# A change to a kernel

A Trainium2 kernel in raw Bass. Each change is traced through the code before it is run; then its result is given, and at the end why.

## The inputs

From the reference program:

~~~python
D_MODEL = 2048
BATCH = 1
SEQ = 256
DEPTH = 1
GRID_W = 64
D_ATTN = D_MODEL // 2
HEAD_DIM = 128
N_ATTN_HEADS = D_ATTN // HEAD_DIM
WIN_R = 8
WIN_C = 16
D_REC = D_MODEL - D_ATTN
REC_BLOCKS = 8
REC_BLOCK_W = D_REC // REC_BLOCKS
CONV_W = 4
C_RG = 8.0
D_IN_PROJ = 3 * D_ATTN + 2 * D_REC
D_FF = -(-8 * D_MODEL // (3 * 256)) * 256
D_PLE = 256
EPS = 1e-6
NEG_INF = -1e9
A_HEADS = D_MODEL // (2 * HEAD_DIM)
A_WIDTH = A_HEADS * HEAD_DIM
DILATED_PAIRS = ((128, 1), (512, 4), (2048, 16))
BLK = 128
ROPE_THETA = 500000.0
A_ROT_DIM = HEAD_DIM // 4
B_HEADS = D_MODEL // (2 * HEAD_DIM)
MLA_Q_RANK = D_MODEL // 4
MLA_KV_RANK = D_MODEL // 4
MLA_NOPE = 128
MLA_ROPE = 64
MLA_V = 128
B_WIDTH = B_HEADS * MLA_V
MIX_WIDTH = A_WIDTH + B_WIDTH
IN_SPLITS = [A_WIDTH, 2 * A_WIDTH, 3 * A_WIDTH, 3 * A_WIDTH + MLA_Q_RANK,
             3 * A_WIDTH + MLA_Q_RANK + MLA_KV_RANK]
IN_COLS = 3 * A_WIDTH + MLA_Q_RANK + MLA_KV_RANK + MLA_ROPE
PEER_HEADS = 8
PEER_N_KEYS = 128
def setup_inputs(seed=0):
    out = dict(first_inputs(seed))
    for name, value in second_inputs(seed + 1).items():
        if name != "x":
            out[name + "_2"] = value
    return out
def setup_inputs(seed=0):
    import zlib
    import numpy as np
    out = dict(_drawn_inputs(seed))
    spreads = {}
    factors = {'b_rg_a': 8.0, 'b_rg_i': 6.383, 'g_ple_pre': 3.607}
    for name, (base, spread) in spreads.items():
        noise = np.random.default_rng([zlib.crc32(name.encode()), seed]).standard_normal(out[name].shape)
        drawn = base * np.exp(spread * noise) if base else spread * noise
        out[name] = __import__('jax').numpy.asarray(drawn.astype(out[name].dtype))
    for name, factor in factors.items():
        out[name] = (out[name] * factor).astype(out[name].dtype)
    return out
~~~

## The kernel

This version passes the check below. Parts that the changes do not touch are left out, as marked.

~~~python
from contextlib import ExitStack, contextmanager
import numpy as np
import concourse.bass as bass
from concourse import mybir
ALU = mybir.AluOpType
ACT = mybir.ActivationFunctionType
AXX = mybir.AxisListType.X
F32 = mybir.dt.float32
F32R = mybir.dt.float32r
I32 = mybir.dt.int32
U32 = mybir.dt.uint32
P = 128
S = 256
T = S // P
D = 2048
# ... lines 16 to 24 left out
KF = FF // P
# ... lines 26 to 41 left out
BAND = 512
CH = 2048
SLOTS = 8
DOWN = KF
# ... lines 46 to 48 left out
ADA_EARLY = 1
ADA_DOWN = ADA_EARLY + KF // 4
ADA_FFN = ADA_DOWN + 7
# ... lines 52 to 61 left out
def down_ada_ends(g):
    return next(m for m in range(DOWN) if (g - ADA_DOWN + 1) * KD <= down_ada(m).stop)
# ... lines 64 to 91 left out
def build_program(nc, io):
    PLAN, N_CHUNKS = stream_plan()
    with ExitStack() as ctx:
# ... lines 95 to 101 left out
        def sem(name):
            if name not in sems:
                sems[name] = ctx.enter_context(nc.semaphore(name))
            return sems[name]
        ring = sb("ring", [P, SLOTS * CH])
        resid = sb("resid", [P, T, D])
        nat = sb("nat", [P, T, D])
# ... lines 109 to 122 left out
        st = sb("st", [P, 32])
        stats = sb("stats", [P, T, 4, 6])
        mv = sb("mv", [P, T, 2])
# ... lines 126 to 130 left out
        bank = [ctx.enter_context(nc.psum_tensor(f"bank{i}", [P, BAND], F32)) for i in range(8)]
# ... lines 132 to 239 left out
        ple_dram = nc.dram_tensor("ple_dram", [P, T * D], F32).ap()
        gelu_dram = nc.dram_tensor("gelu_dram", [P, NEB * S], F32).ap()
        mod_dram = nc.dram_tensor("mod_dram", [6, D], F32).ap()
# ... lines 243 to 245 left out
        for n in ("x_in", "cols_in", "consts_in", "bias_in", "rg_in", "bias_masked", "dve_step", "act_step",
                  "pool_step", "ones_set", "rms_in", "root_out", "hn_ready", "xr_padded",
                  "conv_done", "gates", "gates_taken", "gates_ready", "rec_b2", "rec_root",
                  "rec_scan", "rec_sum", "rec_sq", "row_in", "ssq_in", "resid_piece", "silu_done",
                  "ada_used", "ada_rounded", "ada_sum", "ada_rowsum", "mod_ready", "mod_b_in", "mod_out",
# ... lines 251 to 254 left out
                  "topk_exp_in", "topk_exp_out", "modc_ready", "softplus_in", "softplus_exp",
                  "hid_hi", "hid_ready", "chosen", "gate_summed", "dots_summed", "x_normed",
                  "pproj_in", "pproj_in2", "ple_copied", "ple_stored", "heads_summed", "rec_hi_out",
# ... lines 258 to 264 stand in the diff
        SPLIT_DOWN = SPLIT_GU + 2 * KF
        SPLIT_PG = SPLIT_DOWN + DOWN
        SPLIT_P2 = SPLIT_PG + 16
        SPLIT_PQ, SPLIT_EXP = SPLIT_P2 + P2_N, SPLIT_P2 + P2_N + 16
        assert SPLIT_EXP == N_CHUNKS and SPLIT_P2 == PLAN["lat"]["chunk"]
# ... lines 270 to 272 left out
        def wait_multiplied(eng, phase, j, it=0, per=0):
# ... lines 274 to 280 left out
        def ada_bank(g):
            return bank[0 if isinstance(g, int) and ADA_DOWN - 1 <= g < ADA_DOWN + 3 else 4]
        def wait_bank(pe, phase, o, it=0, per=0):
# ... lines 284 to 286 left out
        def loop(eng, n):
            return eng.Fori(0, n)
        class Steps:
# ... lines 290 to 301 left out
            def loop(self, n, per):
                with self.eng.Fori(0, n) as it:
                    start, self.off = self.n, it * per
                    yield it
                    assert self.n == start + per, (self.n - start, per)
                self.off = 0
                self.n = start + n * per
# ... lines 309 to 423 left out
        class PacedDVE:
# ... lines 425 to 468 left out
            def low(self, h):
# ... lines 470 to 479 left out
                v.scalar_tensor_tensor(out=self.lo[:, h, :], in0=bank[7][:, 0:S],
                                       scalar=self.gain_of(h), in1=self.hi[:, h, :].bitcast(F32), op0=ALU.mult,
                                       op1=ALU.subtract).then_inc(sem(f"{kind}_lo"), 1)
# ... lines 483 to 520 left out
        def mod_hi(a, steps, name, k, hi):
            ps = bank[4 + k % 4][:, 0:S]
            a.wait_ge(sem("x_turned"), TURN_AT[name] + k + 1)
            if k % 2:
                if k >= 2:
                    a.wait_ge(sem("x_lo_out"), TURN_AT[name] + k - 1)
# ... lines 527 to 531 left out
        def mod_lo(v, steps, name, k, hi, lo):
            v.wait_ge(sem("x_hi_out"), TURN_AT[name] + k + 1)
            if k % 2 == 0:
                if k >= 2:
                    v.wait_ge(sem("x_lo_out"), TURN_AT[name] + k - 1)
                steps.link(v.tensor_scalar(pT[:, 0, :], bank[4 + k % 4][:, 0:S], modc[:, 0, k:k + 1], modc[:, 1, k:k + 1],
                                           ALU.mult, ALU.add))
            v.tensor_tensor(lo[:, k, :], pT[:, k % 2, :], hi[:, k, :].bitcast(F32), ALU.subtract).then_inc(
                sem("x_lo_out"), 1)
        def split_turn_lo(v, name, n, hi, lo, scale):
            for k in range(n):
                v.wait_ge(sem("x_hi_out"), TURN_AT[name] + k + 1)
                v.scalar_tensor_tensor(out=lo[:, k, :], in0=bank[4 + k % 4][:, 0:S], scalar=scale(k),
                                       in1=hi[:, k, :].bitcast(F32), op0=ALU.mult, op1=ALU.subtract).then_inc(
                    sem("x_lo_out"), 1)
            v.wait_ge(sem("x_lo_out"), TURN_AT[name] + n)
        @block.sync
        def _(sp_):
# ... lines 550 to 590 left out
            def gateup_round(it, loads):
                for j in range(8):
                    if j < loads:
                        sp_.wait_ge(multiplied, SPLIT_GU + j + 1 + 8 * it)
# ... lines 595 to 632 left out
            sp_.dma_start(mod_rows_u[0:1, :], io["b_ada"][:, G2 * D:(G2 + 1) * D]).then_inc(sem("mod_u_in"), 16)
# ... lines 634 to 640 left out
            sp_.wait_ge(sem("mod_ready"), ADA_G)
# ... lines 642 to 645 left out
            for n in range(2 * T):
                ts, cs = slice(n // 2 * P, (n // 2 + 1) * P), slice(n % 2 * D // 2, (n % 2 + 1) * D // 2)
                sp_.wait_ge(sem("out_ready"), n + 1)
                sp_.dma_start(io["out"][0, ts, cs], resid[:, n // 2, cs]).then_inc(sem("out_done"), 16)
            sp_.wait_ge(sem("out_done"), 16 * 2 * T)
        @block.tensor
        def _(pe):
# ... lines 653 to 677 left out
            for k in range(KD):
                ks = slice(k * P, (k + 1) * P)
                pe.wait_ge(sem("x_lo_out"), TURN_AT["n1"] + k + 1)
# ... lines 681 to 744 left out
            def ada_sum(g, hi=ada_hi, lo=ada_lo):
                pe.wait_ge(sem("ada_sum"), g + 1)
                pe.matmul(ada_bank(g)[:, 0:ADA_W], ones_r, hi, start=True, stop=False)
                pe.matmul(ada_bank(g)[:, 0:ADA_W], ones_r, lo, start=False, stop=True).then_inc(sem("ada_rowsum"), 1)
# ... lines 749 to 758 left out
            for n in range(N_IN + 13, N_IN + 16):
                m = wout_chunk(n, (0,))
                if n % 2:
# ... lines 762 to 769 stand in the diff
            def gateup_round(it, first=False):
                for j in range(8):
                    if j == 1:
                        ada_sum(ADA_EARLY - 1 + it)
# ... lines 774 to 777 left out
                    pe.wait_ge(sem("hi_ready" if high_first else "lo_ready"), SPLIT_GU + j + 1 + 8 * it)
                    wait_bank(pe, "gateup", j, it, 8)
                    if high_first:
# ... lines 781 to 783 left out
                        wait_lo(pe, SPLIT_GU + j)
# ... lines 785 to 789 left out
                    for k in range(KD):
                        ks = slice(k * P, (k + 1) * P)
                        if first and j == 0:
                            pe.wait_ge(sem("x_lo_out"), TURN_AT["h3"] + k + 1)
# ... lines 794 to 801 left out
            pe.wait_ge(sem("mod_ready"), ADA_DOWN - 1)
            def down_chunk(m, halves=range(T), between=None):
                half, q, c = m // (2 * HID_Q), m // 2 % HID_Q, 2 * (m // (2 * HID_Q)) + m % 2
                high_first = m == DOWN - 1 and 0 in halves
                if 0 in halves:
                    pe.wait_ge(sem("hi_ready" if high_first else "lo_ready"), SPLIT_DOWN + m + 1)
                    pe.wait_ge(sem("hid_ready"), half * HID_Q + q + 1)
                    if q == 0 and half:
                        pe.wait_ge(sem("mod_ready"), ADA_DOWN + 3)
# ... lines 811 to 815 left out
                for k in range(4):
                    if k == 2 and between:
                        between()
                    ks = slice(k * BAND, (k + 1) * BAND)
                    for t in halves:
                        ts = slice(t * P, (t + 1) * P)
# ... lines 822 to 825 left out
            def down_sums(m):
                if m == 2:
                    pe.wait_ge(taken, out_no("down", 0))
                    ada_sum(ADA_DOWN - 1)
                for g in range(ADA_DOWN, ADA_FFN - 1):
                    if m == down_ada_ends(g):
                        if g >= ADA_DOWN + 3:
                            pe.wait_ge(taken, out_no("down", 4))
                        ada_sum(g)
            for m in range(DOWN - 3):
                down_chunk(m, between=lambda: down_sums(m)).then_inc(multiplied, 1)
            for m in range(DOWN - 3, DOWN):
                i = down_chunk(m, (0,))
                if m >= DOWN - 2:
                    i.then_inc(sem("down_half"), 1)
# ... lines 841 to 849 stand in the diff
                    m = pe.transpose(bank[4 + k % 4][:, t * P:(t + 1) * P], resid[:, t, k * P:(k + 1) * P], ident[:, :])
                m.then_inc(sem("x_turned"), 1)
            def n4_next(k):
                pe.wait_ge(sem("x_lo_out"), TURN_AT["n4"] + k + 1)
# ... lines 854 to 867 left out
                                    of_half(n4_lo, 4 * q), q == 0, q == 3, halves,
                                    each=(lambda k: n4_next(4 * q + k)) if c == 0 else None)
            for k in range(4):
# ... lines 871 to 876 stand in the diff
                    ada_sum(ADA_FFN)
# ... lines 878 to 886 stand in the diff
            def x2_next(k):
                pe.wait_ge(sem("x_lo_out"), TURN_AT["n5"] + k + 1)
                if k + 4 < KD:
                    x2_turn(k + 4)
            def x2_chunk(i, phase, j, each=None, between=None):
                c, q = j // 4, j % 4
                wait_lo(pe, SPLIT_P2 + i)
                if q == 0:
                    wait_bank(pe, phase, 2 * c + 1)
                moving_chunk(SPLIT_P2 + i, lambda t: out_bank(phase, 2 * c + t), of_half(x2_hi, 4 * q),
                             of_half(x2_lo, 4 * q), q == 0, q == 3, between=between, each=each).then_inc(multiplied, 1)
            def lat_turn(k):
                pe.wait_ge(sem("lat_ready"), 1 + k // KL)
                if k >= 4:
                    pe.wait_ge(sem("x_lo_out"), TURN_AT["n6"] + k - 3)
# ... lines 902 to 904 left out
            def head_turn(e):
                turned, tv, ta = turn_sems("tq")
                if e == 0:
                    pe.wait_ge(sem("x_lo_out"), TURN_AT["n6"] + 2 * KL)
# ... lines 909 to 948 left out
            def lat_tokens(i, o, k0, between=None, each=None):
                wait_lo(pe, SPLIT_P2 + i)
# ... lines 951 to 1016 left out
            def kr_turn():
                pe.wait_ge(sem("kr_summed"), 1)
                pe.wait_ge(sem("x_lo_out"), TURN_AT["n6"] + 2 * KL)
                for t in range(T):
                    m = pe.transpose(bank[4][:, t * 64:(t + 1) * 64], krT[:, t * P:(t + 1) * P], ident[0:64, 0:64])
                m.then_inc(sem("kr_turned"), 1)
# ... lines 1023 to 1030 left out
            pe.wait_ge(sem("x_lo_out"), TURN_AT["n6"] + 2 * KL)
# ... lines 1032 to 1042 left out
            def wo_a_chunk(j):
                c, q = j // 2, j % 2
                wait_lo(pe, SPLIT_P2 + OA_AT + j)
# ... lines 1046 to 1054 left out
            def wo_b_chunk(b, halves=range(T), between=None):
                c, q = OB_ORDER[b]
                if 0 in halves:
                    wait_lo(pe, SPLIT_P2 + OB_AT + b)
# ... lines 1059 to 1088 left out
            for it in range(2):
# ... lines 1090 to 1096 left out
                for j in range(8):
# ... lines 1098 to 1108 left out
                    for k in range(KD):
# ... lines 1110 to 1114 left out
                        if n == SPLIT_PQ:
                            pe.wait_ge(sem("x_lo_out"), TURN_AT["h2"] + k + 1)
# ... lines 1117 to 1150 left out
            pe.wait_ge(sem("mod_ready"), ADA_G)
            def values_of_block(j, it, start=False, stop=False):
# ... lines 1153 to 1155 left out
                for t in reversed(range(T)):
                    if start and t == 0:
                        pe.wait_ge(sem("gelu_done"), NEB)
                    for c in range(D // BAND):
                        ts = slice((j % 2) * S + t * P, (j % 2) * S + (t + 1) * P)
                        cs = slice(c * BAND, (c + 1) * BAND)
# ... lines 1162 to 1170 left out
            for t in range(T):
                for j in range(NEB - PARTS, NEB):
# ... lines 1173 to 1176 left out
                    for c in range(D // BAND):
                        ts = slice((j % 2) * S + t * P, (j % 2) * S + (t + 1) * P)
                        cs = slice(c * BAND, (c + 1) * BAND)
# ... lines 1180 to 1185 left out
        def _(a):
# ... lines 1187 to 1204 left out
            def upper_in(n):
                a.wait_ge(raw_loaded[n % RAW], 16 * (n // RAW + 1))
                if n >= PARTS:
                    a.wait_ge(multiplied, n - PARTS + 1)
                a.activation(ffn_hi[n % PARTS], ffn_raw[n % RAW], ACT.Copy).then_inc(sem("hi_ready"), 1)
            def ada_upper(g, acc=ada_acc, hi=ada_hi):
                a.wait_ge(sem("ada_used"), ADA_SLOTS + KD * g + KD)
                a.wait_ge(sem("ada_rowsum"), g + 1)
                a.activation(hi, acc, ACT.Copy).then_inc(sem("ada_rounded"), 1)
# ... lines 1214 to 1218 left out
            a.activation(resid[:, 1, :], nat[:, 1, :], ACT.Square, accum_out=st[:, 1:2]).then_inc(sem("x_normed"), 1)
# ... lines 1220 to 1332 left out
            for i in range(4, 13):
# ... lines 1334 to 1339 left out
                upper_in(N_IN + 3 + i)
                if i == 10:
                    ada_upper(0)
            def mixed_squares(n, t, c):
                a.wait_ge(sem("mixed_piece"), n + 1)
                a.activation(bank[5][:, :], mixed1[:, t, c * BAND:(c + 1) * BAND], ACT.Square,
                             accum_out=ssq[:, t, c:c + 1]).then_inc(sem("mixed_sq"), 1)
                a.wait_ge(sem("mixed_sq"), n + 1)
# ... lines 1348 to 1350 left out
            def resid_squares(n0, halves=range(T), junk=bank[6][:, :]):
                for t in halves:
                    for c in range(4):
                        a.wait_ge(sem("resid_piece"), n0 + t * 4 + c + 1)
                        if n0 + t + c:
                            a.wait_ge(sem("ssq_in"), n0 + t * 4 + c)
# ... lines 1357 to 1362 stand in the diff
                root(t, 2 + t, 1)
                resid_squares(0, (t,))
                root(t, 2 + t, 1)
# ... lines 1366 to 1373 stand in the diff
                wait_multiplied(a, "gateup", j - PARTS, it, 8)
                a.activation(ffn_hi[j % PARTS], ffn_raw[j % RAW], ACT.Copy).then_inc(sem("hi_ready"), 1)
            def gated(it, uppers):
                for j in range(4):
# ... lines 1378 to 1381 left out
                    for c in (2 * j, 2 * j + 1):
                        if c == 7:
                            ada_upper(ADA_EARLY + it)
# ... lines 1385 to 1399 left out
            with loop(a, KF // 4 - 1) as it:
# ... lines 1401 to 1408 left out
            for m in range(4, DOWN):
                if m % 2 == 0 and 2 <= m // 2 < 2 * HID_Q:
                    hidden_hi(m // 2)
# ... lines 1412 to 1418 stand in the diff
                a.wait_ge(raw_loaded[j % RAW], 16 * ((SPLIT_PG + j) // RAW + 1))
                wait_multiplied(a, "pgate", j - PARTS)
                a.activation(ffn_hi[j % PARTS], ffn_raw[j % RAW], ACT.Copy).then_inc(sem("hi_ready"), 1)
            def down_squares(t):
                for c in (2, 3):
                    if t == 0:
                        a.wait_ge(sem("down_half"), c - 1)
                    else:
                        wait_multiplied(a, "down", DOWN - 4 + c)
# ... lines 1428 to 1452 left out
                    n4_upper(4 * q + k)
            pgate_upper(4)
# ... lines 1455 to 1460 stand in the diff
                elif t == 0:
                    a.wait_ge(sem("pgate_half"), 1)
# ... lines 1463 to 1466 left out
            for j in range(4, 16):
# ... lines 1468 to 1474 left out
                if j == 13:
                    ada_upper(ADA_FFN)
            def n5_half(t, first, last):
                a.wait_ge(sem("root_taken"), 5 + t)
                a.activation(nat[:, t, first:last], resid[:, t, first:last], ACT.Identity, scale=st[:, 16 + t:17 + t],
                             bias=st[:, 26 + t:27 + t]).then_inc(sem("hn_ready"), 1)
# ... lines 1481 to 1483 left out
            upper_in(SPLIT_P2)
# ... lines 1485 to 1489 left out
            root(0, 2, 1)
            root(1, 3, 1)
# ... lines 1492 to 1505 stand in the diff
                    wait_multiplied(a, "lat", 4 * c + 3)
                    ps = out_bank("lat", 2 * c + t)
# ... lines 1508 to 1537 left out
            for i in range(4, P2_N - 3):
# ... lines 1539 to 1555 left out
                if i == 16:
                    a.wait_ge(sem("kr_turned"), 1)
                    a.activation(rot[:, :, 8 * 64:9 * 64], bank[4][:, 0:T * 64].rearrange("p (t c) -> p t c", t=T),
                                 ACT.Copy).then_inc(sem("kr_out"), 1)
# ... lines 1560 to 1598 left out
            a.activation(nat[:, 0, :], resid[:, 0, :], ACT.Square, bias=st[:, 29:30], accum_out=st[:, 31:32]).then_inc(
# ... lines 1600 to 1691 left out
        def _(v):
# ... lines 1693 to 1731 left out
            def lower_in(n, part=None):
                v.wait_ge(sem("hi_ready"), n + 1)
                cs = slice(0, CH) if part is None else slice(part * CH // 2, (part + 1) * CH // 2)
                i = v.tensor_tensor(raw_lo[n % RAW][:, cs], ffn_raw[n % RAW][:, cs], ffn_hi[n % PARTS][:, cs].bitcast(F32),
                                    ALU.subtract)
                if part == 0:
                    mark(i)
                else:
                    i.then_inc(sem("lo_ready"), 1)
# ... lines 1741 to 1743 left out
            for k in range(KD):
                v.wait_ge(sem("x_hi_out"), TURN_AT["n1"] + k + 1)
                v.scalar_tensor_tensor(out=x1_lo[:, k, :], in0=bank[4 + k % 4][:, 0:S], scalar=x_gain(k),
                                       in1=x1_hi[:, k, :].bitcast(F32), op0=ALU.mult, op1=ALU.subtract).then_inc(
                    sem("x_lo_out"), 1)
# ... lines 1749 to 1856 left out
            for b in range(RB):
# ... lines 1858 to 1860 left out
                v.scalar_tensor_tensor(out=rec1_lo[:, b, :], in0=recH[:, b * S:(b + 1) * S], scalar=gain("g_rec_out")(b),
                                       in1=rec1_hi[:, b, :].bitcast(F32), op0=ALU.mult, op1=ALU.subtract).then_inc(
# ... lines 1863 to 1868 left out
            def ada(k, g, ring_=ada_ring, acc=ada_acc):
                s = k % ADA_SLOTS
                v.wait_ge(ada_loaded[s // 2], 16 * (KD // ADA_SLOTS) * g + 16 * (k // ADA_SLOTS + 1))
                if k == 0:
                    if not isinstance(g, int) or g:
                        v.wait_ge(sem("ada_sum"), g)
# ... lines 1875 to 1880 left out
            def ada_end(g, acc=ada_acc, hi=ada_hi, lo=ada_lo):
                v.wait_ge(sem("ada_rounded"), g + 1)
                v.wait_ge(sem("ada_rowsum"), g + 1)
                v.tensor_tensor(lo, acc, hi.bitcast(F32), ALU.subtract).then_inc(sem("ada_sum"), 1)
            def ada_row(g):
                v.wait_ge(sem("ada_rowsum"), g + 2)
                v.wait_ge(sem("mod_b_in"), 16 * g + 16)
                v.tensor_tensor(mod_row[0:1, :], ada_bank(g)[0:1, 0:ADA_W], mod_row[0:1, :], ALU.add).then_inc(
                    sem("mod_ready"), 1)
# ... lines 1890 to 1892 left out
            def mixed_in(n, t, c):
                o = 8 + 2 * c + t
                if t == 0 and c >= 2:
                    v.wait_ge(sem("mixed_half"), c - 1)
                else:
                    wait_multiplied(v, "wout", 9 + 2 * c)
                v.wait_ge(taken, out_no("wout", 8) + n)
                cs = slice(c * BAND, (c + 1) * BAND)
                v.scalar_tensor_tensor(out=mixed1[:, t, cs], in0=wout_bank(o)[:, :], scalar=st[:, 22 + t:23 + t],
# ... lines 1902 to 1907 stand in the diff
                rms_n[0] += 1
                v.tensor_scalar(st[:, t:t + 1], st[:, t:t + 1], 1.0 / D, EPS, ALU.mult, ALU.add).then_inc(sem("rms_in"), 1)
# ... lines 1910 to 1913 left out
            lower_in(N_IN + 8)
            mean_roots(1)
            v.memset(conv_tmp[:, :, :], 0.0).then_inc(sem("zeros_set"), 1)
            lower_in(N_IN + 9)
            some_ada(4)
            lower_in(N_IN + 10)
            some_ada(8)
            lower_in(N_IN + 11)
            some_ada(12)
            lower_in(N_IN + 12)
# ... lines 1924 to 1954 stand in the diff
                ps = out_bank("gateup", c)
                if c % 2 == 0:
# ... lines 1957 to 1965 left out
            def ffn_lower(j, it=0):
                v.wait_ge(sem("hi_ready"), SPLIT_GU + j + 1 + 8 * it)
                v.tensor_tensor(raw_lo[j % RAW], ffn_raw[j % RAW], ffn_hi[j % PARTS].bitcast(F32), ALU.subtract)\
                    .then_inc(sem("lo_ready"), 1)
            def gateup_round(it, first=False, last=False):
                for c in range(8):
# ... lines 1972 to 1976 left out
                    if c == 1:
                        ada_row(ADA_EARLY - 1 + it)
# ... lines 1979 to 1984 left out
                ada_end(ADA_EARLY + it)
            def down_lower(m):
                v.wait_ge(sem("hi_ready"), SPLIT_DOWN + m + 1)
                v.tensor_tensor(raw_lo[m % RAW], ffn_raw[m % RAW], ffn_hi[m % PARTS].bitcast(F32), ALU.subtract)\
                    .then_inc(sem("lo_ready"), 1)
            def hidden_lo(n):
                v.wait_ge(sem("hid_hi"), n + 1)
                v.tensor_tensor(hid_part(n)[:, 1], hid_raw[n % HID_Q], hid_part(n)[:, 0].bitcast(F32),
                                ALU.subtract).then_inc(sem("hid_ready"), 1)
# ... lines 1994 to 1996 left out
            with steps.loop(KF // 4 - 2, 4) as it:
                gateup_round(it + 1)
            gateup_round(KF // 4 - 1, last=True)
            for m in range(3, DOWN):
                if m % 2 == 0 and 2 <= m // 2 < 2 * HID_Q:
                    hidden_lo(m // 2)
                if 2 * HID_Q + 6 <= m < 2 * HID_Q + 10:
                    o = m - 2 * HID_Q - 6
                    cs = slice(o // 2 * BAND, (o // 2 + 1) * BAND)
                    v.wait_ge(taken, out_no("down", o) + 1)
                    v.wait_ge(sem("row_in"), 16 * (T + 3))
                    mark(v.tensor_tensor(nat[:, o % 2, cs], nat[:, o % 2, cs], aux[:, 1, cs], ALU.mult))
                if m == 3:
                    ada_row(ADA_DOWN - 1)
# ... lines 2011 to 2017 stand in the diff
                    if not ended or ADA_DOWN + i // KD == ended[0]:
                        ada(i % KD, ADA_DOWN + i // KD)
                if m < DOWN - 3:
                    down_lower(m)
                for g in ended:
                    ada_end(g)
                    for i in down_ada(m):
                        if ADA_DOWN + i // KD > g:
                            ada(i % KD, ADA_DOWN + i // KD)
            for g in range(ADA_DOWN, ADA_FFN - 1):
                if down_ada_ends(g) + 3 >= DOWN:
                    ada_row(g)
            def pgate_lower(j):
                v.wait_ge(sem("hi_ready"), SPLIT_PG + j + 1)
                v.tensor_tensor(raw_lo[j % RAW], ffn_raw[j % RAW], ffn_hi[j % PARTS].bitcast(F32), ALU.subtract)\
                    .then_inc(sem("lo_ready"), 1)
# ... lines 2034 to 2040 left out
            def down_taken(t, c):
                cs = slice(c * BAND, (c + 1) * BAND)
                v.wait_ge(sem("down_sq"), 2 * t + c - 1)
                v.tensor_tensor(nat[:, t, cs], down_bank(2 * c + t)[:, :], aux[:, 1, cs], ALU.mult).then_inc(taken, 1)
            def add_piece(t, c):
                cs = slice(c * BAND, (c + 1) * BAND)
                v.scalar_tensor_tensor(out=resid[:, t, cs], in0=nat[:, t, cs], scalar=st[:, 16 + t:17 + t],
                                       in1=resid[:, t, cs], op0=ALU.mult, op1=ALU.add).then_inc(sem("resid_piece"), 1)
            def down_scale(t):
# ... lines 2050 to 2052 left out
                one_root(t, D, EPS, st[:, t:t + 1], lambda: down_taken(t, 3))
                v.wait_ge(taken, out_no("down", 6 + 2 * t))
            n4_gain = gain("g_ple_pre")
            def n4_lower(k):
                v.wait_ge(sem("x_hi_out"), TURN_AT["n4"] + k + 1)
# ... lines 2058 to 2068 stand in the diff
            add_piece(1, 0)
            add_piece(1, 1)
            for q in range(4):
# ... lines 2072 to 2075 left out
                pgate_lower(1 + q)
            v.wait_ge(sem("ssq_in"), 16)
            link(v.tensor_copy(st[:, 0:1], st[:, 4:5]))
# ... lines 2079 to 2084 stand in the diff
                v.wait_ge(taken, out_no("pgate", 2 * c + t) + 1)
                link(v.tensor_tensor(nat[:, t, s], nat[:, t, s], ple[:, t, s], ALU.mult))
                link(v.tensor_tensor_reduce(ple[:, t, s], nat[:, t, s], nat[:, t, s], 1.0, 0.0, ALU.mult, ALU.add,
                                            ssq[:, t, c:c + 1]))
            def gated_row(c, t):
                s = slice(c * BAND, (c + 1) * BAND)
                mark(v.tensor_tensor(nat[:, t, s], nat[:, t, s], aux[:, 0, s], ALU.mult))
            for j in range(4, 16):
                if j % 4 == 3:
                    for t in range(T):
                        gated_piece(j // 4 - 1, t)
# ... lines 2096 to 2102 stand in the diff
                    ada(2 * (j - 5), ADA_FFN)
                    ada(2 * (j - 5) + 1, ADA_FFN)
                if j == 13:
                    ada_end(ADA_FFN)
            ada_row(ADA_FFN)
            lower_in(SPLIT_P2)
# ... lines 2109 to 2111 left out
            def joined(t):
                wait()
                link(v.scalar_tensor_tensor(out=resid[:, t, :], in0=nat[:, t, :], scalar=st[:, 16 + t:17 + t],
                                            in1=resid[:, t, :], op0=ALU.mult, op1=ALU.add))
                for c in range(4):
                    mark(v.bn_stats(stats[:, t, c, :], resid[:, t, c * BAND:(c + 1) * BAND]))
                wait()
                link(v.bn_aggr(mv[:, t, :], stats[:, t, :, :].rearrange("p c s -> p (c s)")))
            def normed(t):
                link(v.tensor_scalar(st[:, 26 + t:27 + t], mv[:, t, 0:1], st[:, 16 + t:17 + t], -1.0, ALU.mult, ALU.mult))
                v.memset(mxs[:, 0, 0:1], 0.0).then_inc(sem("root_taken"), 1)
            gated_sum(0)
            one_root(0, D, EPS, st[:, 0:1], lambda: gated_row(3, 0))
            joined(0)
            gated_sum(1)
            one_root(0, 1.0, EPS_LN, mv[:, 0, 1:2],
                     lambda: one_root(1, D, EPS, st[:, 1:2], lambda: gated_row(3, 1)))
            normed(0)
# ... lines 2130 to 2137 stand in the diff
                        mark(v.bn_stats(stats[:, t, c, :], resid[:, t, c * BAND:(c + 1) * BAND]))
                wait()
                for t in range(t0, tn):
                    mark(v.bn_aggr(mv[:, t, :], stats[:, t, :, :].rearrange("p c s -> p (c s)")))
                wait()
                rms_n[0] += 1
                v.tensor_scalar(st[:, 0:2], mv[:, :, 1:2].rearrange("p t o -> p (t o)"), EPS_LN, None, ALU.add)\
# ... lines 2145 to 2147 left out
            def layer_normed(dst, t):
                return v.tensor_scalar(dst[:, t, :], resid[:, t, :], mv[:, t, 0:1], st[:, 16 + t:17 + t],
                                       ALU.subtract, ALU.mult)
            v.wait_ge(sem("modc_ready"), 1)
            for q in range(4):
                for k in range(4 * q, 4 * q + 4):
                    mod_lo(v, steps, "n5", k, x2_hi, x2_lo)
                lower_in(SPLIT_P2 + 1 + q)
# ... lines 2156 to 2172 left out
            def lat_lower(k):
                v.wait_ge(sem("x_hi_out"), TURN_AT["n6"] + k + 1)
                v.scalar_tensor_tensor(out=lat_lo[:, k, :], in0=bank[4 + k % 4][:, 0:S], scalar=lat_gain(k),
                                       in1=lat_hi[:, k, :].bitcast(F32), op0=ALU.mult, op1=ALU.subtract).then_inc(
                    sem("x_lo_out"), 1)
# ... lines 2178 to 2214 left out
            def add_a(c, t):
                cs = slice(c * BAND, (c + 1) * BAND)
# ... lines 2217 to 2221 left out
            def add_b(c, t):
                cs = slice(c * BAND, (c + 1) * BAND)
# ... lines 2224 to 2230 left out
                v.scalar_tensor_tensor(out=nat[:, t, cs], in0=wo_b_bank(c, t)[:, :], scalar=st[:, 22 + t:23 + t],
                                       in1=gain_row[:, cs], op0=ALU.mult, op1=ALU.mult).then_inc(taken, 1)
# ... lines 2233 to 2240 left out
            for i in range(3, P2_N - 3):
# ... lines 2242 to 2247 left out
                if i == 10:
# ... lines 2249 to 2251 left out
                    v.memset(mxs[:, 0, 0:1], 0.0).then_inc(sem("kr_summed"), 1)
                if i == 17:
                    v.wait_ge(sem("kr_out"), 1)
                    v.wait_ge(sem("mod_out"), 16 * ADA_U)
# ... lines 2256 to 2332 left out
            v.tensor_scalar(nat[:, 1, 0:D // 2], resid[:, 1, 0:D // 2], mv[:, 1, 0:1], st[:, 17:18],
                            ALU.subtract, ALU.mult).then_inc(sem("h2_ready"), 1)
# ... lines 2335 to 2356 left out
            def lower(j, it=0):
                v.wait_ge(sem("hi_ready"), SPLIT_EXP + j + 1 + PARTS * it)
                v.tensor_tensor(part_lo[j % PARTS], raw[j % RAW],
                                part_hi[j % PARTS].bitcast(F32), ALU.subtract).then_inc(sem("lo_ready"), 1)
# ... lines 2361 to 2372 left out
            def shifted():
                val4 = tk_val.rearrange("p t h k -> p (t h) k")
                v.tensor_tensor(tk_abf[:, 0].rearrange("p t h k -> p (t h) k"), val4,
                                val4[:, :, 0:1].to_broadcast([P, T * 2, 16]), ALU.subtract).then_inc(
# ... lines 2377 to 2491 left out
            def coefficients_lo(q, it=0):
                v.wait_ge(sem("coef_hi_ready"), q + 1 + PARTS // 2 * it)
                v.tensor_tensor(coef_lo[:, q % 2, :], weight_in[:, q % 2, :], coef_hi[:, q % 2, :].bitcast(F32),
                                ALU.subtract).then_inc(sem("coef_ready"), 1)
            for j in range(WOVEN, NEB):
# ... lines 2497 to 2507 left out
                if i in (KD + 2, 2 * KD + 2, 3 * KD + 2, 4 * KD + 2):
# ... lines 2509 to 2511 left out
                    v.tensor_tensor(mod_rows_u[0:1, at:at + ADA_W], ada_bank(g)[0:1, 0:ADA_W],
                                    mod_rows_u[0:1, at:at + ADA_W], ALU.add).then_inc(sem("mod_ready"), 1)
# ... lines 2514 to 2525 left out
            for t in range(T):
# ... lines 2527 to 2533 left out
                for half in range(2):
                    cs = slice(half * D // 2, (half + 1) * D // 2)
                    v.scalar_tensor_tensor(out=resid[:, t, cs], in0=result[:, t, cs], scalar=st[:, 16 + t:17 + t],
                                           in1=last_rows[2][:, cs], op0=ALU.mult, op1=ALU.add).then_inc(
                        sem("out_ready"), 1)
        @block.gpsimd
        def _(g_):
# ... lines 2541 to 2558 left out
            for half in range(2):
                q = slice(GRID_W * half, GRID_W * (half + 1))
# ... lines 2561 to 2569 left out
            def row_in(dst, name, s, dram=None):
                src = io["rows"][ROW_NAMES.index(name):ROW_NAMES.index(name) + 1, :] if dram is None else dram
                g_.dma_start(dst, src.to_broadcast([P, D])).then_inc(s, 16)
            g_.wait_ge(multiplied, N_IN)
            for t in range(T):
                g_.dma_start(resid[:, t, :], io["x"][0, t * P:(t + 1) * P, :]).then_inc(sem("row_in"), 16)
            g_.wait_ge(multiplied, N_IN + 8)
            row_in(aux[:, 0, :], "g_mix_post", sem("row_in"))
            def mod_piece(g):
                at = bass.ds(g * ADA_W, ADA_W) if not isinstance(g, int) else slice(g * ADA_W, (g + 1) * ADA_W)
                flat = mod_dram.rearrange("(o m) d -> o (m d)", o=1)
                if not isinstance(g, int):
                    g_.wait_ge(sem("mod_out"), 16 * g)
                    g_.nop(nofuse=True)
                g_.dma_start(mod_row[0:1, :], io["b_ada"][:, at]).then_inc(sem("mod_b_in"), 16)
                g_.wait_ge(sem("mod_ready"), g + 1)
                g_.nop(nofuse=True)
                g_.dma_start(flat[:, at], mod_row[0:1, :]).then_inc(sem("mod_out"), 16)
            mod_piece(0)
            with loop(g_, ADA_DOWN + 1) as it:
# ... lines 2590 to 2599 stand in the diff
                    g_.dma_start(modc[:, n, :], mod_dram[m].rearrange("(k p) -> p k", p=P)).then_inc(
                        sem("modc_in"), 16)
            mod_piece(ADA_FFN)
            g_.wait_ge(sem("mod_out"), 16 * ADA_U)
            g_.dma_start(masks.rearrange("p m t k -> p (m t k)"), io["masks"]).then_inc(sem("misc_in"), 16)
            g_.dma_start(subk.rearrange("p a k -> p (a k)"), io["subk"]).then_inc(sem("sk_in"), 16)
            g_.wait_ge(multiplied, SPLIT_P2)
            row_in(gain_row, None, sem("rows_in"), mod_dram[G1:G1 + 1, :])
            g_.wait_ge(sem("x_hi_out"), TURN_AT["n5"] + KD)
            g_.wait_ge(sem("x_lo_out"), TURN_AT["n5"] + KD)
# ... lines 2610 to 2615 left out
            for n in range(ZERO_PIECES):
                g_.wait_ge(multiplied, SPLIT_P2 + QK_AT + 2 * n)
# ... lines 2618 to 2621 left out
            g_.wait_ge(multiplied, SPLIT_P2 + OB_AT)
# ... lines 2623 to 2651 left out
            g_.wait_ge(sem("mod_ready"), ADA_G)
# ... lines 2653 to 2748 left out
~~~

## The check

Each version is built for the chip and then run in the instruction-level simulator with its race detector on. The run must end, and the outputs must be finite and agree with the reference within bounds. A version can fail by a data race, a semaphore race, a deadlock, NaN or inf, wrong values, a read of memory that it has not written, or a refusal by the build. The simulator fills memory that was never written with NaN and refuses most reads of bytes that still belong to an earlier tile.

## Change 1, to the kernel above

~~~diff
--- before.py
+++ after.py
@@ -258,7 +258,7 @@
                   "rec_lo_out", "means", "means_ready", "root_taken", "pproj_done", "mixed_half",
                   "mixed_piece", "mixed_sq", "h3_normed", "yg_gelu", "mod_u_in", "mod_u_out",
                   "down_half", "down_sq", "pgate_half", "wo_half", "x_turned", "x_hi_out",
-                  "x_lo_out", "kr_summed", "kr_turned", "kr_out"):
+                  "x_lo_out", "h3_first", "hn_first", "kr_summed", "kr_turned", "kr_out"):
             sem(n)
         raw_loaded = [sem(f"raw_loaded{i}") for i in range(RAW)]
         SPLIT_GU = N_IN + N_WOUT
@@ -762,8 +762,11 @@
                     m.then_inc(sem("mixed_half"), 1)
             for n in range(N_IN + 13, N_IN + 16):
                 wout_chunk(n, (1,)).then_inc(multiplied, 1)
-            pe.wait_ge(sem("h3_normed"), 2 * T)
             def h3_turn(k):
+                if k in (0, 4):
+                    pe.wait_ge(sem("h3_first"), 3 + k // 4)
+                if k == 8:
+                    pe.wait_ge(sem("h3_normed"), T)
                 for t in range(T):
                     m = pe.transpose(bank[4 + k % 4][:, t * P:(t + 1) * P], nat[:, t, k * P:(k + 1) * P], ident[:, :])
                 m.then_inc(sem("x_turned"), 1)
@@ -841,9 +844,7 @@
             for m in range(DOWN - 3, DOWN):
                 i = down_chunk(m, (1,))
                 i.then_inc(multiplied, 1)
-                if m == DOWN - 3:
-                    ada_sum(ADA_FFN - 1)
-            pe.wait_ge(sem("mod_ready"), ADA_FFN)
+            pe.wait_ge(sem("mod_ready"), ADA_FFN - 1)
             def n4_turn(k):
                 pe.wait_ge(sem("resid_piece"), 8 + 4 + k // 4 + 1)
                 for t in range(T):
@@ -871,6 +872,8 @@
                 n4_turn(k)
             for j in range(13):
                 pgate_chunk(j).then_inc(multiplied, 1)
+                if j == 6:
+                    ada_sum(ADA_FFN - 1)
             for j in range(13, 16):
                 m = pgate_chunk(j, (0,))
                 if j == 13:
@@ -878,9 +881,13 @@
             m.then_inc(sem("pgate_half"), 1)
             for j in range(13, 16):
                 pgate_chunk(j, (1,)).then_inc(multiplied, 1)
-            pe.wait_ge(sem("hn_ready"), 3)
             pe.wait_ge(sem("mod_ready"), ADA_U)
             def x2_turn(k):
+                if k in (0, 4):
+                    pe.wait_ge(sem("hn_ready"), 1)
+                    pe.wait_ge(sem("hn_first"), k // 4 + 1)
+                if k == 8:
+                    pe.wait_ge(sem("hn_ready"), 2)
                 for t in range(T):
                     m = pe.transpose(bank[4 + k % 4][:, t * P:(t + 1) * P], nat[:, t, k * P:(k + 1) * P], ident[:, :])
                 m.then_inc(sem("x_turned"), 1)
@@ -1357,6 +1364,7 @@
                         i = a.activation(junk, resid[:, t, c * BAND:(c + 1) * BAND], ACT.Square,
                                          accum_out=ssq[:, t, c:c + 1])
                         i.then_inc(sem("ssq_in"), 1)
+            upper_in(SPLIT_GU)
             for t in range(T):
                 mixed_squares(4 + 2 * t, t, 2)
                 mixed_squares(5 + 2 * t, t, 3)
@@ -1366,8 +1374,6 @@
                 a.wait_ge(sem("root_taken"), 2 + t)
                 a.activation(nat[:, t, 1024:2048], resid[:, t, 1024:2048], ACT.Copy, scale=st[:, 16 + t:17 + t]).then_inc(
                     sem("h3_normed"), 1)
-                if t == 0:
-                    upper_in(SPLIT_GU)
             split_turn_hi(a, "h3", KD, h3_hi, gain("g_ffn_pre"))
             def ffn_upper(j, it=0):
                 a.wait_ge(raw_loaded[j % RAW], 16 * ((SPLIT_GU + j) // RAW + 1) + 32 * it)
@@ -1412,7 +1418,7 @@
                 if 2 * HID_Q + 2 <= m < 2 * HID_Q + 6:
                     down_out(m - 2 * HID_Q - 2)
                 down_upper(m)
-                for g in range(ADA_DOWN, ADA_FFN):
+                for g in range(ADA_DOWN, ADA_FFN - 1):
                     if m == down_ada_ends(g):
                         ada_upper(g)
             def pgate_upper(j):
@@ -1455,6 +1461,7 @@
             a.wait_ge(sem("down_sq"), 4)
             resid_squares(8, (1,), down_junk)
             root()
+            ada_upper(ADA_FFN - 1)
             def gate_out(c, t):
                 if c < 3:
                     wait_multiplied(a, "pgate", 4 * c + 3)
@@ -1492,14 +1499,11 @@
             n5_half(0, 0, D)
             upper_in(SPLIT_P2 + 1)
             root(1, 3, 1)
-            upper_in(SPLIT_P2 + 2)
             n5_half(1, D // 2, D)
             a.wait_ge(sem("modc_ready"), 1)
             for q in range(4):
                 x_uppers(q)
-                if q in (0, 2):
-                    upper_in(SPLIT_P2 + 3 + q // 2)
-            upper_in(SPLIT_P2 + 5)
+                upper_in(SPLIT_P2 + 2 + q)
             upper_in(SPLIT_P2 + 6)
             def lat_out(c):
                 for t in range(T):
@@ -1902,6 +1906,8 @@
                                        in1=mixed1[:, t, cs], op0=ALU.mult, op1=ALU.add).then_inc(taken, 1)
                 v.wait_ge(taken, out_no("wout", 8) + n + 1)
                 v.memset(mxs[:, 0, 0:1], 0.0).then_inc(sem("mixed_piece"), 1)
+            def mixed_row(t, c):
+                cs = slice(c * BAND, (c + 1) * BAND)
                 mark(v.tensor_tensor(nat[:, t, cs], mixed1[:, t, cs], aux[:, 0, cs], ALU.mult))
             def half_roots(t):
                 link(v.tensor_reduce(st[:, t:t + 1], ssq[:, t:t + 1, :], AXX, ALU.add))
@@ -1924,31 +1930,46 @@
             ada_end(0)
             v.wait_ge(sem("row_in"), 16 * (T + 1))
             mixed_in(0, 0, 0)
+            mixed_row(0, 0)
             mixed_in(1, 1, 0)
+            mixed_row(1, 0)
             lower_in(N_IN + 13)
             lower_in(N_IN + 14)
             mixed_in(2, 0, 1)
+            mixed_row(0, 1)
             mixed_in(3, 1, 1)
+            mixed_row(1, 1)
             lower_in(N_IN + 15)
-            for t in range(T):
-                mixed_in(4 + 2 * t, t, 2)
-                mixed_in(5 + 2 * t, t, 3)
-                if t == 1:
-                    lower_in(SPLIT_GU, 0)
+            def first_joined(t):
                 v.wait_ge(sem("mixed_sq"), 6 + 2 * t)
                 half_roots(t)
                 for c in range(4):
                     cs = slice(c * BAND, (c + 1) * BAND)
                     v.scalar_tensor_tensor(out=resid[:, t, cs], in0=nat[:, t, cs], scalar=st[:, 16 + t:17 + t],
                                            in1=resid[:, t, cs], op0=ALU.mult, op1=ALU.add).then_inc(sem("resid_piece"), 1)
-                if t == 1:
-                    lower_in(SPLIT_GU, 1)
+            def first_normed(t):
                 v.wait_ge(sem("ssq_in"), 4 * t + 4)
                 v.wait_ge(sem("resid_piece"), 4 * t + 4)
                 half_roots(t)
                 v.memset(mxs[:, 0, 0:1], 0.0).then_inc(sem("root_taken"), 1)
-                v.tensor_scalar(nat[:, t, 0:1024], resid[:, t, 0:1024], st[:, 16 + t:17 + t], None, ALU.mult).then_inc(
-                    sem("h3_normed"), 1)
+                for c in range(2):
+                    cs = slice(c * BAND, (c + 1) * BAND)
+                    v.tensor_scalar(nat[:, t, cs], resid[:, t, cs], st[:, 16 + t:17 + t], None, ALU.mult).then_inc(
+                        sem("h3_first"), 1)
+            mixed_in(4, 0, 2)
+            mixed_row(0, 2)
+            lower_in(SPLIT_GU, 0)
+            mixed_in(5, 0, 3)
+            mixed_row(0, 3)
+            first_joined(0)
+            mixed_in(6, 1, 2)
+            mixed_row(1, 2)
+            first_normed(0)
+            mixed_in(7, 1, 3)
+            mixed_row(1, 3)
+            first_joined(1)
+            lower_in(SPLIT_GU, 1)
+            first_normed(1)
             split_turn_lo(v, "h3", KD, h3_hi, h3_lo, gain("g_ffn_pre"))
             def summed(c, it):
                 wait_multiplied(v, "gateup", c, it, 8)
@@ -2011,7 +2032,7 @@
                 for g in range(ADA_DOWN, ADA_FFN):
                     if m == down_ada_ends(g) + 3:
                         ada_row(g)
-                ended = [g for g in range(ADA_DOWN, ADA_FFN) if m == down_ada_ends(g)]
+                ended = [g for g in range(ADA_DOWN, ADA_FFN - 1) if m == down_ada_ends(g)]
                 if m >= DOWN - 3:
                     down_lower(m)
                 for i in down_ada(m):
@@ -2058,11 +2079,10 @@
                 v.scalar_tensor_tensor(out=n4_lo[:, k, :], in0=bank[4 + k % 4][:, 0:S], scalar=n4_gain(k),
                                        in1=n4_hi[:, k, :].bitcast(F32), op0=ALU.mult, op1=ALU.subtract).then_inc(
                     sem("x_lo_out"), 1)
+            pgate_lower(0)
             down_scale(0)
             for c in range(4):
                 add_piece(0, c)
-            ada_row(ADA_FFN - 1)
-            pgate_lower(0)
             v.wait_ge(sem("ssq_in"), 12)
             link(v.tensor_reduce(st[:, 4:5], ssq[:, 0:1, :], AXX, ALU.add))
             down_scale(1)
@@ -2079,6 +2099,7 @@
             link(v.tensor_reduce(st[:, 1:2], ssq[:, 1:2, :], AXX, ALU.add))
             roots(D, EPS, dst=24)
             v.memset(mxs[:, 0, 0:1], 0.0).then_inc(sem("root_taken"), 1)
+            ada_end(ADA_FFN - 1)
             v.wait_ge(sem("ple_stored"), 32)
             def gated_piece(c, t):
                 s = slice(c * BAND, (c + 1) * BAND)
@@ -2096,7 +2117,9 @@
                         gated_row(j // 4 - 1, t)
                 if j > 4:
                     pgate_lower(j)
-                if j == 8:
+                if j == 9:
+                    ada_row(ADA_FFN - 1)
+                if j == 14:
                     v.wait_ge(sem("modc_in"), 32)
                     v.tensor_scalar(modc[:, 0, :], modc[:, 0, :], 1.0, None, ALU.add).then_inc(sem("modc_ready"), 1)
                 if 5 <= j < 13:
@@ -2130,8 +2153,10 @@
             joined(1)
             one_root(1, 1.0, EPS_LN, mv[:, 1, 1:2])
             normed(1)
-            v.tensor_scalar(nat[:, 1, 0:D // 2], resid[:, 1, 0:D // 2], mv[:, 1, 0:1], st[:, 17:18],
-                            ALU.subtract, ALU.mult).then_inc(sem("hn_ready"), 1)
+            for c in range(2):
+                cs = slice(c * BAND, (c + 1) * BAND)
+                v.tensor_scalar(nat[:, 1, cs], resid[:, 1, cs], mv[:, 1, 0:1], st[:, 17:18],
+                                ALU.subtract, ALU.mult).then_inc(sem("hn_first"), 1)
             def layer_stats(n, t0=0, tn=T, stats_done=False):
                 for t in range(t0, tn) if not stats_done else ():
                     for c in range(4):
@@ -2590,10 +2615,12 @@
                 mod_piece(it + 1)
             row_in(aux[:, 1, :], "g_ffn_post", sem("row_in"))
             row_in(aux[:, 0, :], "g_ple_post", sem("row_in"))
-            with loop(g_, ADA_FFN - ADA_DOWN - 2) as it:
+            with loop(g_, ADA_FFN - ADA_DOWN - 3) as it:
                 mod_piece(it + ADA_DOWN + 2)
             g_.wait_ge(sem("hid_ready"), 2 * HID_Q)
             g_.dma_start(ple.rearrange("p t c -> p (t c)"), ple_dram).then_inc(sem("ple_stored"), 16)
+            g_.wait_ge(sem("mod_out"), 16 * (ADA_FFN - 1))
+            mod_piece(ADA_FFN - 1)
             g_.wait_ge(sem("mod_out"), 16 * ADA_FFN)
             with nc.allow_non_contiguous_dma(reason="two short vectors by channel"):
                 for n, m in enumerate((SC1, SH1)):
~~~

### Trace

1. Hunks in order.
 - Semaphore names: `h3_first`, `hn_first` added.
 - PE `h3_turn`: one wait on `h3_normed` becomes waits at k 0, 4 and 8.
 - PE down end: `ada_sum(ADA_FFN - 1)` removed; `mod_ready` wait lowered by one.
 - PE pgate: `ada_sum(ADA_FFN - 1)` after chunk 6, in bank 4.
 - PE `x2_turn`: split waits.
 - ACT: `upper_in(SPLIT_GU)` earlier; `ada_upper(ADA_FFN - 1)` out of the down loop to after `root()`; `upper_in(SPLIT_P2 + 2..5)` spread over q.
 - DVE: `mixed_row` split out of `mixed_in`; t loop unrolled and interleaved; norm in two column pieces; `ended` shortened; `pgate_lower(0)` earlier; `ada_end`, `ada_row` and the `modc` add moved; n5 half in two pieces.
 - Pool: loop one shorter, explicit `mod_piece(ADA_FFN - 1)` after the `ple` load.

2. `h3_first` counts. `first_normed(0)` gives 1 and 2, `first_normed(1)` gives 3 and 4. Turn k=0 waits 3: columns 0:512 of t=0 and t=1 are both written. k=4 (columns 512:640) waits 4. k=8 (columns 1024 on) waits `h3_normed` 2, and ACT makes one increment per t. k=5..7 and 9..15 follow on the PE queue. k=15 reads up to 2048, the end of ACT's piece. Every byte has a writer before its read.

3. Did the removed full wait also protect the banks? Turns k=1 and 2 write banks 5 and 6, where ACT puts the junk of `mixed_squares` and `resid_squares`. `first_joined(1)` waits `mixed_sq` 8, and `first_normed(1)` waits `ssq_in` 8 before its first increment, so count 3 implies all junk writes are over. The `mixed_in` reads precede on DVE, each confirmed by a `taken` wait. ACT's remaining work before `h3_normed` writes SBUF only. The PSUM collision rule is respected.

4. Interleaving on DVE: mixed_in 4, 5, first_joined(0), mixed_in 6, first_normed(0), mixed_in 7, first_joined(1), first_normed(1). The n order 4, 5, 6, 7 matches `taken` ≥ base+n and `mixed_piece` n+1. ACT runs squares 4, 5, root, resid squares 0..3, root, nat half, then squares 6, 7. The root requests remain joined0, normed0, joined1, normed1. ACT's squares 6 need piece 7, given before first_normed(0), which needs only ssq 4: no cycle. `mixed_in(6)` now reads a wout bank while ACT may write bank 6 for t=0. Could output 13 lie in bank 6? In the version that passes, that junk is written while outputs 13 and 15 are still unread, and it would overwrite them; so 13 is not there.

5. Is `nat` complete when `first_joined(t)` reads it? `mixed_row(t,3)` is a `mark`, and `half_roots` opens with `link`, which orders the marked steps as it did before. The Trainium skill's Vector-engine page warns that a same-engine read after write needs a semaphore; the `link` and root exchange stand between. The norm pieces write `nat` after `resid_piece` 4t+4, so the reads by the residual adds have ended.

6. `lower_in(SPLIT_GU, 0)` now precedes first_joined(0) and waits `hi_ready` SPLIT_GU+1. Would ACT still be behind? `upper_in(SPLIT_GU)` moved before the t loop, so it needs only the load and `multiplied` SPLIT_GU-PARTS+1. Those chunks need at most `lower_in(N_IN + 15)`, issued before mixed_in(4), and banks freed by earlier outputs. No cycle is visible. The second half's `lo_ready` follows links after the first half.

7. The ada group g=ADA_FFN-1. In the down loop `ended` stops at ADA_FFN-2, so all adds for g run through the `not ended` arm, or the second loop where FFN-2 ends. Does `ada_row(g)` fire inside the loop at ends+3? The earlier version had a separate `ada_row(ADA_FFN - 1)` too, so that arm lies past DOWN, else the row would be added twice. ACT: `ada_upper(g)` after `root()` needs `ada_rowsum` g+1, from `ada_sum(g-1)` in the down phase. DVE `ada_end(g)` then gives `ada_sum` g+1. PE after chunk 6 waits g+1; chunks 5 and 6 need `pgate_lower` 5 and 6, behind `ada_end` on DVE. `ada_row(g)` at j=9 waits `ada_rowsum` g+2, reached by PE after chunk 6. The chain ends.

8. Accumulator reuse: `ada(0, ADA_FFN)` at j=5 waits `ada_sum` ADA_FFN, which `ada_end(g)` just raised after ACT's read. `ada_upper(ADA_FFN)` waits `ada_rowsum` ADA_FFN+1, so the hi buffer has been read by PE. `ada_end(ADA_FFN)` at j=13 waits the same for lo.

9. Bank 4 under `ada_sum(g)`. n4 turns are k=0..15; k=12 uses bank 4 last. `n4_next(15)` in chunk 3 waits for all 16 lower halves, so the bank is read out. `n4_turn(0)` itself needs bank 4 free of group FFN-2: `mod_ready` ADA_FFN-1 is exactly that row's read. `ada_sum(ADA_FFN)` at j=13 waits for `ada_end(ADA_FFN)`, later on DVE than `ada_row(g)`. Does pgate output 4 or 5 lie in bank 4 between chunks 8 and 9? `out_bank` is left out. The n4 turns fill banks 4 to 7 during chunks 0..3, and gateup, with eight outputs, carries ada sums in bank 4, which points to outputs in banks 0 to 3; not proved.

10. Pool. First loop: pieces 1..ADA_DOWN+1; second, FFN-DOWN-3 = 4 trips: DOWN+2..DOWN+5 = FFN-2. Then the explicit piece FFN-1 after `mod_out` 16*(FFN-1), which supplies the wait that an integer g skips, so `mod_row` is not overwritten early. `ple` now loads after `hid_ready` 2*HID_Q and no longer behind `mod_ready` ADA_FFN. That move avoids a cycle, since DVE waits `ple_stored` 32 before `ada_row(g)`. Which bytes `ple` shares is left out; the printed guard is `hid_ready`, which means the gateup results are consumed. `modc` loads after `mod_out` 16*ADA_FFN, which needs j=9; DVE waits `modc_in` at j=14. Ordered, and piece ADA_FFN follows with `ada_row(ADA_FFN)`.

11. `pgate_lower(0)` before `down_scale(0)` waits `hi_ready` SPLIT_PG+1. Whether ACT's `pgate_upper(0)` comes before its root for t=0 stands in lines left out. Its printed waits, the load and a chunk PARTS back, do not need `down_scale`, so no cycle is shown.

12. `x2_turn`: `hn_ready` 1 is ACT's t=0 whole row, `hn_first` 1 and 2 are t=1 columns 0:512 and 512:1024, `hn_ready` 2 the rest. k=0, 4, 8 match. Each semaphore now has a single incrementing engine. Bank 4 is covered by `mod_ready` ADA_U.

13. `upper_in` order: P2+1, then 2, 3, 4, 5 after q=0..3, then 6. DVE `lower_in(SPLIT_P2 + 1 + q)` follows `mod_lo` of q. Lower P2+2 after q=1 needs upper +2 after q=0. x_uppers(3) needs turns from chunk 2, hence lower P2+2: available. `hi_ready` counts stay in order.

14. Weighing: every printed count and order closes. The riskiest new access is `ada_sum(ADA_FFN - 1)` into bank 4 amid pgate, closed by `n4_next`'s wait on `x_lo_out` TURN_AT["n4"]+k+1 and by the DVE order before `ada_sum(ADA_FFN)`. What remains are unseen lines: the bytes under `ple`, the pgate banks and ACT's place for `pgate_upper(0)`. A pass is forecast; a data race on `ple` or a hang would be the likeliest alternatives.

Verdict before the run: it passes the check (chance of passing: 77 in 100).

### Result

The version passed the check. It also gave the right result on a Trainium2 chip.

## Why change 1 passed

A near version failed with a data race:

~~~text
PsumBankConflict: PSUM bank conflict (core 0): PE WRITE(bank5) and the earlier Activation WRITE(bank5) both use PSUM bank 5, partitions 0-31, and nothing orders them: the earlier instruction is Activation instruction #237 and engine PE is only synchronized with Activation instructions through #235.
Prior Instruction I-10730 : ACT Activation wait:S[mixed_piece]>=7 out=[dt.float32@bank5_set:[[512, 128], [1, 512]], dt.float32@ssq_set+6:[[8, 128], [1, 1]]] in=[dt.float32@big_set+5120:[[11264, 128], [1, 512]], 0, 1, 0] func=ActivationFunctionType.Square  update:S[mixed_sq]++1
[cut]
~~~

From that version to this one:

~~~diff
--- before.py
+++ after.py
@@ -764,6 +764,6 @@
                 wout_chunk(n, (1,)).then_inc(multiplied, 1)
             def h3_turn(k):
-                if k % 4 == 0:
-                    pe.wait_ge(sem("h3_first"), T + (T if k else 0))
+                if k in (0, 4):
+                    pe.wait_ge(sem("h3_first"), 3 + k // 4)
                 if k == 8:
                     pe.wait_ge(sem("h3_normed"), T)
~~~

The tightest place is the first wait of `h3_turn`. Turn k=1 writes `bank[5]`, the bank into which `mixed_squares` sends its junk for both halves, and the change runs `first_normed(0)` before the t=1 squares are over. `h3_first` rises twice per half: `first_normed(0)` gives 1 and 2, `first_normed(1)` gives 3 and 4.

The line that holds is `pe.wait_ge(sem("h3_first"), 3 + k // 4)`. Count 3 comes only from `first_normed(1)`, which follows `first_joined(1)` and its wait for `mixed_sq` 8, and itself waits for `ssq_in` 8. So the last junk writes to banks 5 and 6 have completed.

The near version waited for `T + (T if k else 0)`, which is 2 at k=0, and the t=0 half alone meets it. Its message names the rest: the Activation Square waiting `mixed_piece` >= 7, accumulating into `ssq_set+6` (t=1, c=2), wrote bank 5 while PE was synchronized only through #235. Likely turns 0 to 3 could also have read t=1 columns of `nat` before they were normalised.

The rule is in the message and in the Trainium skill's PSUM page, which agree: two engines on one bank and 32-partition quadrant need an order. The near version on a chip: not run.

The trace in hindsight. The forecast was right. Step 3 decided it: "count 3 implies all junk writes are over", with step 2 giving the counts 1 to 4. Step 14 ranked `ada_sum(ADA_FFN - 1)` as the riskiest access, while the near version broke at the `h3_first` wait that steps 2 and 3 had closed. Steps 6, 9, 10 and 11 rested partly on left-out lines: the value of `PARTS`, `out_bank`, the bytes under `ple`, and the place of `pgate_upper(0)`. The passing check settles for this version that none of these gives a race or a hang in the simulator; the chip's right result is a separate observation.

To carry over. When a full wait is split into counts so that work can start earlier, check which half supplies each count, and whether the old wait also kept the consumer's PSUM banks clear of another engine's scratch writes.
